# A change to a kernel

A Trainium2 kernel in Tile for eight cores. Each change is traced through the code before it is run; then its result is given, and at the end why.

## The inputs

From the reference program:

~~~python
D_MODEL = 1024
BATCH = 1
SEQ = 1024
DEPTH = 1
HEAD_DIM = 64
BLOCK_Q = 128
N_SB_HEADS = 4
DIL_PATTERNS = ((128, 1), (512, 4), (2048, 16))
N_DIL_GROUPS = len(DIL_PATTERNS)
N_DIL_HEADS = 4
N_FOX_HEADS = 4
N_DIFF_HEADS = 4
DIFF_QK_DIM = HEAD_DIM // 2
N_BRANCH = 4
BRANCH_WIDTH = 4 * HEAD_DIM
D_FF = 4 * D_MODEL
RMS_EPS = 1e-6
N_ALIBI = N_DIL_GROUPS * N_DIL_HEADS + N_DIFF_HEADS
SB_W = N_SB_HEADS * HEAD_DIM
DIL_W = N_DIL_GROUPS * N_DIL_HEADS * HEAD_DIM
FOX_W = N_FOX_HEADS * HEAD_DIM
DIFF_QK_W = N_DIFF_HEADS * 2 * DIFF_QK_DIM
DIFF_V_W = N_DIFF_HEADS * HEAD_DIM
GATE_W = N_BRANCH * D_MODEL
SPLIT_SIZES = (SB_W,) * 3 + (DIL_W,) * 3 + (FOX_W,) * 3 + (N_FOX_HEADS,) + (DIFF_QK_W, DIFF_QK_W, DIFF_V_W) + (GATE_W,)
D_IN = sum(SPLIT_SIZES)
SPLIT_OFFSETS = tuple(sum(SPLIT_SIZES[:i + 1]) for i in range(len(SPLIT_SIZES) - 1))
kernel_name = 'hybrid_gated_four_mixer_decoder'
_drawn_inputs = setup_float32
def setup_float32(seed: int = 0) -> dict:
    key = jax.random.key(0)
    ks = jax.random.split(key, 16)
    nrm = lambda k, shape, scale: jax.random.normal(k, shape, jnp.float32) * scale
    return {
        'x': nrm(ks[0], (BATCH, SEQ, D_MODEL), 1.0),
        'mix_norm_g': 1.0 + nrm(ks[1], (DEPTH, D_MODEL), 0.05),
        'w_in': nrm(ks[2], (DEPTH, D_MODEL, D_IN), D_MODEL ** -0.5),
        'b_forget': jax.random.uniform(ks[3], (DEPTH, N_FOX_HEADS), jnp.float32, 1.0, 4.0),
        'lambda_q1': nrm(ks[4], (DEPTH, DIFF_QK_DIM), 0.1),
        'lambda_k1': nrm(ks[5], (DEPTH, DIFF_QK_DIM), 0.1),
        'lambda_q2': nrm(ks[6], (DEPTH, DIFF_QK_DIM), 0.1),
        'lambda_k2': nrm(ks[7], (DEPTH, DIFF_QK_DIM), 0.1),
        'diff_norm_g': 1.0 + nrm(ks[8], (DEPTH, HEAD_DIM), 0.05),
        'w_branch': nrm(ks[9], (DEPTH, N_BRANCH, BRANCH_WIDTH, D_MODEL), BRANCH_WIDTH ** -0.5),
        'w_out': nrm(ks[10], (DEPTH, D_MODEL, D_MODEL), D_MODEL ** -0.5),
        'mlp_norm_g': 1.0 + nrm(ks[11], (DEPTH, D_MODEL), 0.05),
        'w_up': nrm(ks[12], (DEPTH, D_MODEL, D_FF), D_MODEL ** -0.5),
        'w_down': nrm(ks[13], (DEPTH, D_FF, D_MODEL), D_FF ** -0.5),
        'final_norm_g': 1.0 + nrm(ks[14], (D_MODEL,), 0.05),
    }
def setup_float32(seed=0):
    import zlib
    import numpy as np
    out = dict(_drawn_inputs(seed))
    spreads = {}
    factors = {'lambda_k1': 3.351, 'lambda_q2': 6.506, 'lambda_k2': 6.227, 'diff_norm_g': 2.957}
    for name, (base, spread) in spreads.items():
        noise = np.random.default_rng([zlib.crc32(name.encode()), seed]).standard_normal(out[name].shape)
        drawn = base * np.exp(spread * noise) if base else spread * noise
        out[name] = __import__('jax').numpy.asarray(drawn.astype(out[name].dtype))
    for name, factor in factors.items():
        out[name] = (out[name] * factor).astype(out[name].dtype)
    return out
def setup_inputs():
    return {k: jnp.asarray(v).astype(jnp.bfloat16) for k, v in setup_float32(0).items()}
~~~

## The kernel

This version passes the check below. Parts that the changes do not touch are left out, as marked.

~~~python
import numpy as np
import ml_dtypes
from concourse import mybir, bass
from concourse.replica_groups import get_dma_mask_from_physical, logical_to_physical_core_id
from concourse.libnrt import PhysicalAddress
AF = mybir.ActivationFunctionType
AL = mybir.AluOpType
AX = mybir.AxisListType
BF = mybir.dt.bfloat16
F32 = mybir.dt.float32
NEG = -1.0e30
KB = 1024
MASKS = ["Z0", "Z1", "Z2", "SC0", "Z3", "Z4", "Z5", "SC1", "TC0", "TC1", "ST0", "ST1", "SN0", "SN1",
         "D0S", "D0S_", "D0S__", "D0T", "D0T_", "D0T__", "D1Sp", "D1Sd", "D1Td", "D1Tp", "D2T", "D2S",
         "UGE", "UOX", "UXO", "MONE"]
MI = {n: i for i, n in enumerate(MASKS)}
def _bf(a):
    return np.asarray(a, dtype=np.float32).astype(ml_dtypes.bfloat16)
def _masks():
    out = np.zeros((2, 128, len(MASKS), 128), np.float32)
    a = np.arange(128)
    row, col = a[:, None], a[None, :]
    for r in range(2):
        def put(n, v):
            out[r, :, MI[n], :] = v
        def neg(ok):
            return np.where(ok, 0.0, NEG)
# ... lines 28 to 55 left out
def _pieces(v):
    v = np.asarray(v, np.float64)
    hi = v.astype(ml_dtypes.bfloat16).astype(np.float64)
    mid = (v - hi).astype(ml_dtypes.bfloat16).astype(np.float64)
    lo = (v - hi - mid).astype(ml_dtypes.bfloat16).astype(np.float64)
    return [hi, mid, lo]
# ... lines 62 to 85 left out
def _f32c():
    out = np.zeros((128, 132), np.float32)
    out[:, 0:128] = np.eye(128)
    out[0:4, 128:132] = np.triu(np.ones((4, 4)), 1)
    return out
def input_shard_spec():
    return {}
def kernel(tc, ins, outs):
    nc = tc.nc
    pe, act, dve, pool, sp = nc.tensor, nc.scalar, nc.vector, nc.gpsimd, nc.sync
    ET = mybir.EngineType
    GROUP = [list(range(8))]
# ... lines 98 to 105 left out
    DS = 32 ** -0.5
    with tc.sbuf_pool(name="cst", bufs=1) as cp, tc.sbuf_pool(name="main", bufs=1) as mp, \
            tc.psum_pool(name="ps", bufs=1) as pp:
        def bank(shape, dt=F32, name="T", tag="T"):
            return pp.tile(shape, dt, name=name, tag=tag, bufs={"T": 3, "O": 2, "gp": 1, "S": 2}[tag])
        def mt(shape, dt, name, off, bufs=1, tag=None):
            return mp.tile(shape, dt, name=name, tag=tag or name, bufs=bufs, offset=int(off * KB))
        xt = mt([128, 4, 1024], BF, "xt", 0)
        idt = cp.tile([128, 128], BF, name="idt")
        ident = idt[:]
        gT = cp.tile([128, 8], BF, name="gT")
        W = mt([128, 8, 14, 64], BF, "W", 16)
        WV = mt([128, 8, 257], BF, "WV", 30)
        WG = mt([128, 8, 768], BF, "WG", 42.25)
# ... lines 120 to 125 left out
        def xload(j):
            sp.dma_start(out=xt[:, j, :], in_=xv[bass.ds(pr, 1), j].rearrange("o i d -> (o i) d"))
        for j in range(2):
            xload(j)
        def wcol(dst, base):
            sp.dma_start(out=dst, in_=w_in[:, :, bass.ds(ph * 64 + base, 64)])
        for s, base in enumerate((512, 2304, 3584, 4356)):
# ... lines 133 to 139 left out
        QA = mt([128, 5, 512], BF, "QA", 74.25)
        SBQ = mt([64, 512], BF, "SBQ", 80.25)
        KA = mt([128, 8, 512], BF, "KA", 66.25)
        SBK = mt([64, 2, 512], BF, "SBK", 81.25)
        mk = cp.tile([128, len(MASKS), 128], BF, name="mk")
        def M(n, w=1):
            return mk[:, MI[n]:MI[n] + w, :].rearrange("p m c -> p (m c)")
# ... lines 147 to 156 left out
        bfg = cp.tile([128, 1], BF, name="bfg")
        sp.dma_start(out=bfg[:], in_=ins["b_forget"][0:1, bass.ds(ph, 1)].broadcast_to([128, 1]))
        fc = cp.tile([128, 132], F32, name="fc")
        sp.dma_start(out=fc[:], in_=c_f[:, :])
        identf, upper = fc[:, 0:128], fc[0:4, 128:132]
        ab = cp.tile([4, 2], F32, name="ab")
        sp.dma_start(out=ab[:], in_=c_ab[bass.ds(pr, 1)].rearrange("a o c -> (a o) c").broadcast_to([4, 2]))
        zero = cp.tile([128, 512], BF, name="zero")
# ... lines 165 to 167 left out
        def spin(n):
            for m in range(n):
                pe.matmul(bank([128, 512], name="spin", tag=("O", "gp")[m % 2])[:], lhsT=zero[:, 0:128], rhs=zero[:], start=True, stop=True)
        spin(14)
        mhalf = cp.tile([128, 8], F32, name="mhalf")
        pool.memset(mhalf[:], -0.5)
        warm = cp.tile([128, 1], F32, name="warm")
# ... lines 175 to 182 left out
        gF = cp.tile([128, 8], F32, name="gF")
        dve.tensor_copy(gF[:], gT[:])
        ss = cp.tile([128, 4], F32, name="ss")
        rs = cp.tile([128, 4], F32, name="rs")
        fl = cp.tile([128, 8], F32, name="fl")
        def square(t):
            sq = mt([128, 1024], BF, "sq", 120.75, bufs=2)
            act.activation(sq[:], xt[:, t, :], AF.Square, accum_out=ss[:, t:t + 1])
        def stat(t):
            dve.tensor_scalar(ss[:, t:t + 1], ss[:, t:t + 1], 1.0 / 1024, 1e-6, AL.mult, AL.add)
            pool.tensor_tensor(rs[:, t:t + 1], ss[:, t:t + 1], mhalf[:, 0:1], AL.pow)
        def scale(t):
            dve.tensor_scalar(xt[:, t, :], xt[:, t, :], rs[:, t:t + 1], None, AL.mult)
            ta = bank([128, 5, 128], BF, name="ta")
            tb = bank([128, 3, 128], BF, name="tb", tag="S")
            for k in range(8):
                pe.transpose(ta[:, k, :] if k < 5 else tb[:, k - 5, :], xt[:, t, k * 128:(k + 1) * 128], ident)
            return ta, tb
        def evac(t, tp):
            c = slice(t * 128, (t + 1) * 128)
            dve.tensor_tensor(hT[:, 0:5, c], tp[0][:], gT[:, 0:5].unsqueeze(2).broadcast_to([128, 5, 128]), AL.mult)
            for k in range(5, 8):
                act.activation(hT[:, k, c], tp[1][:, k - 5, :], AF.Copy, scale=gF[:, k:k + 1])
        def vproj(t):
            pv = bank([128, 257], name="pv", tag="O")
            for k in range(8):
                pe.matmul(pv[:], lhsT=hT[:, k, t * 128:(t + 1) * 128], rhs=WV[:, k, :],
                          start=k == 0, stop=k == 7)
            act.activation(Vt[:, t, :, 0:64], pv[:, 0:256].rearrange("p (m c) -> p m c", c=64), AF.Copy)
            act.activation(fl[:, t:t + 1], pv[:, 256:257], AF.Copy)
        tps = {}
        def khalf(ps, t0):
            c = slice(t0 * 128, t0 * 128 + 256)
            for k in range(8):
                pe.matmul(ps[:, c], lhsT=W[:, k, 2:4, :].rearrange("p s c -> p (s c)"), rhs=hT[:, k, c],
                          start=k == 0 and t0 == 0, stop=k == 7, skip_group_check=True)
# ... lines 219 to 241 left out
        def proj(slots, tag="T"):
            ps = bank([128, 512], name="pj", tag=tag)
            for k in range(8):
                pe.matmul(ps[:], lhsT=W[:, k, 2 * slots:2 * slots + 2, :].rearrange("p s c -> p (s c)"), rhs=hT[:, k, :],
                          start=k == 0, stop=k == 7)
            return ps
        def perm(ap, c):
            return ap.rearrange("p (m c) -> p c m", c=c)
        SBKf = SBK[:].rearrange("p a c -> p (a c)")
        KF = KA[:].rearrange("p s c -> p (s c)")
        spt = mt([128, 8, 512], BF, "spt", 88.75)
        def zstep(S):
            j0 = S % 4
            w = 512 - 128 * j0
            z = bank([128, 512], name="z", tag="O")
            pe.matmul(z[:, 0:w], lhsT=SBKf[:, S * 128:(S + 1) * 128], rhs=SBQ[:, j0 * 128:512], start=True, stop=True)
            s = spt[:, S, 0:w]
            act.activation(s, z[:, 0:w], AF.Softplus)
            pool.tensor_tensor(s[:, 0:128], s[:, 0:128], M(f"ST{S // 4}"), AL.mult)
        ps = kps
        act.activation(SBK[:, 0, :], ps[0:64, :], AF.Copy)
        act.activation(KA[0:64, 0, :], ps[64:128, :], AF.Copy)
        ps = proj(3, "S")
# ... lines 265 to 280 left out
        lamv = cp.tile([128, 4, 32], BF, name="lamv")
        for n, nm_ in enumerate(("lambda_q1", "lambda_k1", "lambda_q2", "lambda_k2")):
            sp.dma_start(out=lamv[:, n, :], in_=ins[nm_][0:1, :].broadcast_to([128, 32]))
        dg = cp.tile([128, 64], BF, name="dg")
        sp.dma_start(out=dg[:], in_=ins["diff_norm_g"][0:1, :].broadcast_to([128, 64]))
        g2T = cp.tile([128, 8], BF, name="g2T")
        sp.dma_start(out=g2T[:], in_=ins["mlp_norm_g"][0].rearrange("(k p) -> p k", p=128))
        xl = cp.tile([128, 1024], BF, name="xl")
        sp.dma_start(out=xl[:], in_=ins["x"][0, bass.ds(pid * 128, 128), :])
        nm = cp.tile([128, 6, 4], BF, name="nm")
        nmp = cp.tile([128, 3, 2, 2], BF, name="nmp")
        junk = cp.tile([128, 512], BF, name="junk")
        tm = cp.tile([128, 12], F32, name="tm")
        MZ = M("Z0", 8).rearrange("p (o c) -> p o c", o=2)
        def masked_max(out, scores, mask, init=3.0e38):
            n = [int(v) for v in scores.shape[1:]]
            jk = junk[:, 0:int(np.prod(n))]
            if len(n) == 2:
                jk = jk.rearrange("p (a b) -> p a b", a=n[0])
            dve.tensor_tensor_reduce(jk, scores, mask, -1.0, init, AL.add, AL.min, out)
        def maxrow(slot, tag="T"):
            mr = bank([1, 512], name="mr", tag=tag)
            for j in range(4):
                pe.matmul(mr[0:1, j * 128:(j + 1) * 128], lhsT=nm[:, slot, j:j + 1], rhs=ident, start=True, stop=True)
            return mr
        def smax_diff():
            for j in range(4):
                w = (j + 1) * 128
                m = MZ[:, :, 512 - w:512]
                for part in range(1 if j < 2 else 2):
                    tiles = [bank([128, 512], name="S", tag="S" if j in (0, 2) and part == 0 or j == 3 and part == 0 else "T") for c in range(2)]
                    for o in (range(2) if j < 2 else (part,)):
                        x0 = o * w if j < 2 else 0
                        for c in range(2):
                            rows = slice(64 * c, 64 * c + 36)
                            pe.matmul(tiles[c][:, x0:x0 + w], lhsT=QA[rows, 4, j * 128:(j + 1) * 128],
                                      rhs=KA[rows, 6 + o, 0:w], start=o == 0 or j >= 2, stop=o == 1 or j >= 2,
                                      skip_group_check=True)
                    for c in range(2):
                        t_, q_ = tm[:, 4 * c + j:4 * c + j + 1], nm[:, 1 + c, j:j + 1]
                        if j < 2:
                            masked_max(q_, tiles[c][:, 0:2 * w].rearrange("p (o c) -> p o c", o=2), m)
                        elif part == 0:
                            masked_max(t_, tiles[c][:, 0:w], m[:, 0])
                        else:
                            masked_max(q_, tiles[c][:, 0:w], m[:, 1], t_)
                    yield
        def setmax_diff():
            mrs = [maxrow(1), maxrow(2)]
            act.activation(QA[32:33, 4, :], mrs[0][0:1, :], AF.Copy)
            dve.tensor_copy(QA[96:97, 4, :], mrs[1][0:1, :])
        ps = proj(0)
        act.activation(SBQ[:], ps[0:64, :], AF.Copy, scale=0.125)
        act.activation(QA[0:64, 0, :], ps[64:128, :], AF.Copy, scale=0.125)
        ps = proj(2)
        act.activation(QA[0:64, 1, :], ps[0:64, :], AF.Copy, scale=0.125)
        dve.tensor_scalar(QA[0:32, 4, :], ps[64:96, :], DS, None, AL.mult)
        dve.tensor_scalar(QA[64:96, 4, :], ps[96:128, :], DS, None, AL.mult)
        zstep(0)
        zstep(1)
        ps = proj(4)
        dve.tensor_scalar(QA[0:64, 2, :].rearrange("p (c m) -> p c m", c=2), perm(ps[0:64, :], 2), 0.125, None, AL.mult)
        act.activation(QA[0:64, 3, :].rearrange("p (c m) -> p c m", c=8), perm(ps[64:128, :], 8), AF.Copy, scale=0.125)
        sdiff = smax_diff()
        next(sdiff)
        zstep(2)
        zstep(3)
        nbf = cp.tile([128, 1], F32, name="nbf")
        pool.tensor_scalar(nbf[:], bfg[:], -1.0, None, AL.mult)
        fsp = cp.tile([128, 8], F32, name="fsp")
        act.activation(fsp[:], fl[:], AF.Softplus, scale=-1.0, bias=nbf[:])
        ps = proj(5)
        dve.tensor_copy(KA[0:64, 4, :].rearrange("p (c m) -> p c m", c=2), perm(ps[0:64, :], 2))
        act.activation(KA[0:64, 5, :].rearrange("p (c m) -> p c m", c=8), perm(ps[64:128, :], 8), AF.Copy)
        next(sdiff)
        zstep(4)
        zstep(5)
        next(sdiff)
        ftp = bank([4, 2, 128], F32, name="ftp", tag="gp")
        for o in range(2):
            pe.matmul(ftp[:, o, :], lhsT=fsp[:, 4 * o:4 * o + 4], rhs=identf, start=True, stop=True)
        fo = cp.tile([4, 2, 128], F32, name="fo")
        fg = cp.tile([4, 128], F32, name="fg")
        fcum = cp.tile([4, 128], F32, name="fcum")
        fone = cp.tile([4, 128], F32, name="fone")
        pool.memset(fone[:], 1.0)
        dve.tensor_copy(fo[:], ftp[:])
        pool.tensor_tensor(fg[:], fo[:, 0, :], fo[:, 1, :], AL.add)
        dve.tensor_tensor_scan(fcum[:], fone[:], fg[:], 0.0, AL.mult, AL.add)
        ps = proj(6)
        VT = mt([128, 512], BF, "VT", 96.75)
        act.activation(VT[0:64, :].rearrange("p (c m) -> p c m", c=2), perm(ps[0:64, :], 2), AF.Copy)
        act.activation(VT[64:128, :].rearrange("p (c m) -> p c m", c=8), perm(ps[64:128, :], 8), AF.Copy)
        next(sdiff)
        zstep(6)
        zstep(7)
        foff = cp.tile([4, 1], F32, name="foff")
        cn = cp.tile([4, 2, 128], F32, name="cn")
        pc = cp.tile([4, 3, 2, 128], BF, name="pc")
        def cumulate():
            fof = bank([4, 1], name="fof")
            pe.matmul(fof[:], lhsT=upper, rhs=fcum[:, 127:128], start=True, stop=True)
            dve.tensor_copy(foff[:], fof[:])
            dve.tensor_scalar(fcum[:], fcum[:], foff[:], None, AL.add)
            for o in range(2):
                dve.scalar_tensor_tensor(cn[:, o, :], fo[:, 1 - o, :], ab[:, o:o + 1], fcum[:], AL.mult, AL.add)
            yield
            for n in range(3):
                act.activation(pc[:, n], cn[:], AF.Copy)
                if n < 2:
                    pool.tensor_tensor(cn[:], cn[:], pc[:, n], AL.subtract)
                for o in range(2):
                    sp.dma_start(out=KA[65 + n:66 + n, 2 * o, :].rearrange("p (j c) -> p j c", c=128), in_=pc[:, n, o, :])
                yield
        sp2 = mt([128, 768], BF, "sp2", 108.75)
        off2 = (None, 0, 384, 640)
        for j in range(1, 4):
            w = 512 - 128 * j
            pool.tensor_tensor(sp2[:, off2[j]:off2[j] + w], spt[:, j, 0:w], spt[:, 4 + j, 0:w], AL.add)
        wo = mt([128, 8, 1024], BF, "wo", 126.75)
        wov = ins["w_out"][0].rearrange("(k p) d -> p k d", p=128)
        sp.dma_start(out=wo[:, 0:4], in_=wov[:, 0:4])
        mrow = cp.tile([1, 512], F32, name="mrow")
        Y = mt([128, 4, 4, 64], BF, "Y", 118.75)
        rec = cp.tile([128, 4, 4], F32, name="rec")
        G = mt([128, 8, 6, 64], BF, "G", 102.75)
        def smax_dense(slot, ks):
            for j in range(4):
                w = (j + 1) * 128
                m = MZ[:, :, 512 - w:512]
                S = None
                for o in range(2):
                    if S is None or j >= 2:
                        S, c = bank([128, 512], name="S", tag="S"), 0
                    k0 = (ks + 2 * o) * 512
                    pe.matmul(S[:, c:c + w], lhsT=QA[0:71, slot, j * 128:(j + 1) * 128], rhs=KF[0:71, k0:k0 + w],
                              start=c == 0, stop=o == 1 or j >= 2, skip_group_check=True)
                    c += w
                    if j < 2:
                        if o == 1:
                            masked_max(nm[:, slot, j:j + 1], S[:, 0:c].rearrange("p (o c) -> p o c", o=2), m)
                    elif o == 0:
                        masked_max(tm[:, 8 + j:9 + j], S[:, 0:w], m[:, 0])
                    else:
                        masked_max(nm[:, slot, j:j + 1], S[:, 0:w], m[:, 1], tm[:, 8 + j:9 + j])
                    if j >= 2 or o == 1:
                        yield
        def setmax(slot):
            mr = maxrow(slot)
            act.activation(QA[64:65, slot, :], mr[0:1, :], AF.Copy)
        def smax_dil():
            for j in range(4):
                S = bank([128, 512], name="S", tag="S")
                f0 = 0 if j else 64
                view = S[:, 0:384].rearrange("p (o c) -> p o c", o=2)[:, :, f0:192]
                keys = KA[0:71, 1:4:2, :][:, :, max(0, 128 * j - 64):128 * j + 128]
                mask = M("D0S", 3).rearrange("p (o c) -> p o c", o=2)[:, :, f0:192]
                pe.matmul(view, lhsT=QA[0:71, 1, j * 128:(j + 1) * 128], rhs=keys, start=True, stop=False,
                          skip_group_check=True)
                pe.matmul(S[:, 384:512], lhsT=QA[0:71, 3, j * 128:(j + 1) * 128],
                          rhs=KA[0:71, 5, j * 128:(j + 1) * 128], start=False, stop=True, skip_group_check=True)
                masked_max(nm[:, 3, j:j + 1], view, mask)
                masked_max(nm[:, 5, j:j + 1], S[:, 384:512], M("D2S"))
                yield
                c, b = j // 2, j % 2
                w = (b + 1) * 128
                S = bank([128, 512], name="S", tag="S")
                pe.matmul(S[:, 0:w], lhsT=QA[0:71, 2, j * 128:(j + 1) * 128],
                          rhs=KA[0:71, 4, c * 256:c * 256 + w], start=True, stop=True)
                masked_max(nm[:, 4, j:j + 1], S[:, 0:w], M("D1Sp", 2)[:, 256 - w:256])
                yield
        def setmax_dil():
            m0, m1, m2 = maxrow(3), maxrow(4, "S"), maxrow(5, "S")
            act.activation(mrow[:], m0[0:1, :], AF.Copy)
            dve.tensor_tensor(mrow[:].rearrange("o (m c) -> o m c", c=2), mrow[:].rearrange("o (m c) -> o m c", c=2),
                              m1[0:1, :].rearrange("o (c m) -> o m c", c=2), AL.min)
            dve.tensor_tensor(mrow[:].rearrange("o (m c) -> o m c", c=8), mrow[:].rearrange("o (m c) -> o m c", c=8),
                              m2[0:1, :].rearrange("o (c m) -> o m c", c=8), AL.min)
            dve.tensor_copy(QA[64:65, 1, :], mrow[:])
            act.activation(QA[64:65, 2, :].rearrange("o (c m) -> o c m", c=2), perm(mrow[:], 2), AF.Copy)
            dve.tensor_copy(QA[64:65, 3, :].rearrange("o (c m) -> o c m", c=8), perm(mrow[:], 8))
        def newP():
            return mt([128, 512], BF, "PT", 96.75, bufs=6)
        def pv_dense(O, P, S, mix, n):
            j0 = S % 4
            for j in range(j0, 4):
                pe.matmul(O[:, j, 0:n], lhsT=P[:, (j - j0) * 128:(j - j0 + 1) * 128], rhs=Vt[:, S, mix, 0:n],
                          start=S == 0 and j == j0, stop=False, skip_group_check=True)
        pend = []
        def drain(n):
            while len(pend) > n:
                pend.pop(0)()
        def pipelined(order, score, value, done=None, lag=3):
            for S in order:
                P = score(S)
                pend.append(lambda S=S, P=P: value(S, P))
                if S == order[-1] and done is not None:
                    pend.append(done)
                drain(lag)
                yield
        def attn_dense(slot, ks, mix, O, done):
            def score(S):
                j0 = S % 4
                w = 512 - 128 * j0
                T = bank([128, 512])
                pe.matmul(T[:, 0:w], lhsT=KA[0:71, ks + 2 * (S // 4), j0 * 128:(j0 + 1) * 128],
                          rhs=QA[0:71, slot, j0 * 128:512], start=True, stop=False)
                pe.matmul(T[:, 0:128], lhsT=ident, rhs=M(f"TC{S // 4}"), start=False, stop=True)
                P = newP()
                act.activation(P[:, 0:w], T[:, 0:w], AF.Exp)
                return P
            return pipelined(range(8), score, lambda S, P: pv_dense(O(), P, S, mix, 65), done)
        def attn_diff(Os, done):
            def score(S):
                j0 = S % 4
                w = 512 - 128 * j0
                Ts = [bank([128, 512]) for c in range(2)]
                for c in range(2):
                    rows = slice(64 * c, 64 * c + 36)
                    pe.matmul(Ts[c][:, 0:w], lhsT=KA[rows, 6 + S // 4, j0 * 128:(j0 + 1) * 128],
                              rhs=QA[rows, 4, j0 * 128:512], start=True, stop=False)
                Ps = []
                for c in range(2):
                    pe.matmul(Ts[c][:, 0:128], lhsT=ident, rhs=M(f"TC{S // 4}"), start=False, stop=True)
                    P = newP()
                    act.activation(P[:, 0:w], Ts[c][:, 0:w], AF.Exp)
                    Ps.append(P)
                return Ps
            def value(S, Ps):
                for c in range(2):
                    pv_dense(Os[c](), Ps[c], S, 3, 65)
            return pipelined(range(8), score, value, done, 2)
        def attn_sb(O, done):
            def score(S):
                j0 = S % 4
                w = 512 - 128 * j0
                T = bank([128, 512])
                pe.matmul(T[:, 0:w], lhsT=SBKf[:, S * 128:(S + 1) * 128], rhs=SBQ[:, j0 * 128:512], start=True, stop=False)
                pe.matmul(T[:, 0:128], lhsT=ident, rhs=M(f"SN{S // 4}"), start=False, stop=False)
                o = S // 4
                for o2 in range(2):
                    tri = "UGE" if o2 == o else "UXO" if o == 0 else "UOX"
                    pe.matmul(T[:, 0:w], lhsT=M(tri), rhs=spt[:, 4 * o2 + j0, 0:w], start=False, stop=j0 == 3 and o2 == 1)
                for j2 in range(j0 + 1, 4):
                    w2 = 512 - 128 * j2
                    pe.matmul(T[:, (j2 - j0) * 128:w], lhsT=M("MONE"), rhs=sp2[:, off2[j2]:off2[j2] + w2],
                              start=False, stop=j2 == 3)
                P = newP()
                act.activation(P[:, 0:w], T[:, 0:w], AF.Exp)
                return P
            return pipelined((0, 4, 1, 5, 2, 6, 3, 7), score, lambda S, P: pv_dense(O(), P, S, 0, 64), done)
        def attn_dil(OD, done):
            def score0(S):
                j0, o = S % 4, S // 4
                w = 192 if j0 < 3 else 128
                T = bank([128, 512])
                pe.matmul(T[:, 0:w], lhsT=KA[0:71, 1 + 2 * o, j0 * 128:(j0 + 1) * 128],
                          rhs=QA[0:71, 1, j0 * 128:j0 * 128 + w], start=True, stop=True)
                dve.tensor_tensor(T[:, 0:w], T[:, 0:w], M("D0T", 3)[:, o * 192:o * 192 + w], AL.add)
                P = newP()
                act.activation(P[:, 0:w], T[:, 0:w], AF.Exp)
                return P
            def score1(b):
                w = 256 if b % 2 == 0 else 128
                T = bank([128, 512])
                pe.matmul(T[:, 0:w], lhsT=KA[0:71, 4, b * 128:(b + 1) * 128], rhs=QA[0:71, 2, b * 128:b * 128 + w],
                          start=True, stop=False, skip_group_check=True)
                pe.matmul(T[:, 256:384], lhsT=KA[0:71, 5, b * 128:(b + 1) * 128], rhs=QA[0:71, 3, b * 128:(b + 1) * 128],
                          start=False, stop=True, skip_group_check=True)
                P = newP()
                dst, src, cap = P[:, 0:384], T[:, 0:384], M("D1Td", 3)
                if w == 128:
                    dst, src = (v[:, 0:512].rearrange("p (a c) -> p a c", a=2)[:, :, 0:128] for v in (P, T))
                    cap = mk[:, MI["D1Td"]:MI["D1Td"] + 3:2, :]
                dve.tensor_tensor(src, src, cap, AL.add)
                act.activation(dst, src, AF.Exp)
                return P
            def value(s, P):
                D = OD()
                if s < 8:
                    j0 = s % 4
                    w = 192 if j0 < 3 else 128
                    pe.matmul(D[0:65, j0 * 128:j0 * 128 + w], lhsT=Vt[:, s, 1, 0:65], rhs=P[:, 0:w],
                              start=s == 0, stop=False, skip_group_check=True)
                    return
                b = s - 8
                c, mb = b // 2, b % 2
                w = 256 if mb == 0 else 128
                od1 = D[0:65, :].rearrange("v (m c) -> v c m", c=2)
                od2 = D[0:65, :].rearrange("v (m c) -> v c m", c=8)
                pe.matmul(od1[:, c, mb * 128:mb * 128 + w], lhsT=V12[:, 0, b, 0:65], rhs=P[:, 0:w],
                          start=False, stop=False, skip_group_check=True)
                pe.matmul(od2[:, 2 * b:2 * b + 2, :], lhsT=V12[:, 1, b, 0:65], rhs=P[:, 256:384],
                          start=False, stop=b == 3, skip_group_check=True)
            return pipelined(range(12), lambda s: score0(s) if s < 8 else score1(s - 8), value, done)
        def gates():
            for d in range(6):
                gp = bank([128, 512], name="gate", tag="O" if d == 1 else "gp")
                for k in range(8):
                    pe.matmul(gp[:], lhsT=WG[:, k, d * 128:(d + 1) * 128], rhs=hT[:, k, :], start=k == 0, stop=k == 7)
                    if k == 7:
                        act.activation(G[:, :, d, :], gp[:].rearrange("p (s i) -> p s i", s=8), AF.Tanh, scale=0.5)
                    if k % 2 == 1:
                        yield
        gate = gates()
        class Lazy:
            def __init__(self, shape, name, tag="O"):
                self.a, self.t = (shape, name, tag), None
            def __call__(self):
                if self.t is None:
                    self.t = bank(self.a[0], name=self.a[1], tag=self.a[2])
                return self.t
        def fill(n):
            for _ in range(n):
                next(gate, None)
        def run(main, sides, fills):
            for n, _ in enumerate(main):
                fill(int(fills[n]))
                for side in sides:
                    next(side, None)
            for side in sides:
                for _ in side:
                    pass
        def bc(ap):
            return ap.unsqueeze(2).broadcast_to([128, 4, 64])
        def smax_then_set(slot, ks):
            yield
            yield from smax_dense(slot, ks)
            setmax(slot)
            yield
        cum = cumulate()
        fill(1)
        next(cum)
        next(sdiff)
        next(cum)
        fill(1)
        next(sdiff)
        fill(3)
        for _ in cum:
            pass
        sp.dma_start(out=wo[:, 4:8], in_=wov[:, 4:8])
        wbr = mt([128, 2, 4, 1024], BF, "wbr", 142.75)
        wbv = ins["w_branch"][0].rearrange("(t u) (h c) d -> u c t h d", t=2, h=4)
        for u in range(2):
            for t in range(2):
                sp.dma_start(out=wbr[u * 64:(u + 1) * 64, t], in_=wbv[u, :, t])
        g3 = cp.tile([128, 1024], BF, name="g3")
        sp.dma_start(out=g3[:], in_=ins["final_norm_g"].rearrange("(o d) -> o d", o=1).broadcast_to([128, 1024]))
        wupv = ins["w_up"][0].rearrange("(k p) (f c) -> f p k c", p=128, c=512)
        wdnv = ins["w_down"][0].rearrange("(f q p) d -> f p q d", p=128, q=4)
        wup, wdn = [None] * 8, [None] * 8
        for f, off in ((5, 158.75), (6, 166.75), (0, 0), (1, 8), (2, 16), (3, 24), (4, 58.25)):
            wup[f] = mt([128, 8, 512], BF, f"wup{f}", off)
            sp.dma_start(out=wup[f][:], in_=wupv[f])
        vtp = bank([128, 4, 128], BF, name="vtp")
        for b in range(4):
            pe.transpose(vtp[:, b, :], VT[:, b * 128:(b + 1) * 128], ident)
        setmax_diff()
        act.activation(V12[:, 0, :, 0:64], vtp[:, :, 0:64], AF.Copy)
        act.activation(V12[:, 1, :, 0:64], vtp[:, :, 64:128], AF.Copy)
        fill(2)
        lp = cp.tile([128, 2, 32], F32, name="lp")
        pool.tensor_tensor(lp[:], lamv[:, 0:4:2, :], lamv[:, 1:4:2, :], AL.mult)
        ls = cp.tile([128, 2], F32, name="ls")
        dve.tensor_reduce(ls[:], lp[:], AX.X, AL.add)
        le = cp.tile([128, 2], F32, name="le")
        act.activation(le[:], ls[:], AF.Exp)
        nlam = cp.tile([128, 1], F32, name="nlam")
        pool.tensor_tensor(nlam[:], le[:, 1:2], le[:, 0:1], AL.subtract)
        pool.tensor_scalar(nlam[:], nlam[:], -0.2, None, AL.add)
        dg8 = cp.tile([128, 64], F32, name="dg8")
        pool.tensor_scalar(dg8[:], dg[:], 0.8, None, AL.mult)
        df = cp.tile([128, 4, 64], F32, name="df")
        df2 = cp.tile([128, 4, 64], F32, name="df2")
        dss = cp.tile([128, 4], F32, name="dss")
        O1 = Lazy([128, 4, 66], "O1")
        O2 = Lazy([128, 4, 66], "O2")
        OF = Lazy([128, 4, 66], "OF")
        OD = Lazy([66, 512], "OD", "gp")
        OS = Lazy([128, 4, 66], "OS")
        def done1():
            dve.reciprocal(rec[:, 0, :], O1()[:, :, 64])
            dve.tensor_tensor(df[:], O1()[:, :, 0:64], bc(rec[:, 0, :]), AL.mult)
        def done2():
            dve.reciprocal(rec[:, 1, :], O2()[:, :, 64])
            dve.tensor_scalar(rec[:, 1, :], rec[:, 1, :], nlam[:], None, AL.mult)
            dve.tensor_tensor(df2[:], O2()[:, :, 0:64], bc(rec[:, 1, :]), AL.mult)
        def diff_tail():
            dve.tensor_tensor(df[:], df[:], df2[:], AL.add)
            yield
            pool.tensor_tensor(df2[:], df[:], df[:], AL.mult)
            yield
            dve.tensor_reduce(dss[:], df2[:], AX.X, AL.add)
            dve.tensor_scalar(dss[:], dss[:], 1.0 / 64, 1e-6, AL.mult, AL.add)
            pool.tensor_tensor(dss[:], dss[:], mhalf[:, 0:4], AL.pow)
            yield
            dve.tensor_tensor(df[:], df[:], bc(dss[:]), AL.mult)
            yield
            dve.tensor_tensor(Y[:, :, 3, :], df[:], dg8[:].unsqueeze(1).broadcast_to([128, 4, 64]), AL.mult)
        def donef():
            dve.reciprocal(rec[:, 3, :], OF()[:, :, 64])
            dve.tensor_tensor(Y[:, :, 2, :], OF()[:, :, 0:64], bc(rec[:, 3, :]), AL.mult)
        odS = mt([65, 512], F32, "odS", 120.75)
        def doned():
            dve.tensor_copy(odS[:], OD()[0:65, :])
        def done12():
            done1()
            done2()
        run(attn_diff([O1, O2], done12), [smax_then_set(0, 0)], "11111111")
        fill(1)
        run(attn_dense(0, 0, 2, OF, donef), [smax_dil()], "11111111")
        fill(24)
        GR = mt([128, 8, 6, 64], BF, "GR", 110.75)
        with tc.collective(replica_groups=GROUP, shared_outs=[GR[:]], sems=1, stream="gate") as cc:
            inc = cc.remote_dma_broadcast_einops(GR[:], G[:], remote_sem=cc.sems[0], rearrange="R p S d i -> S p R d i")
            cc.wait_inc(cc.sems[0], inc, acquire=[GR[:]])
        G2 = mt([128, 8, 2, 64], BF, "G2", 42.25)
        GR2 = mt([128, 8, 2, 64], BF, "GR2", 116.75)
        def last_gates():
            for d in range(2):
                gp = bank([128, 512], name="gate", tag=("S", "T")[d])
                for k in range(8):
                    pe.matmul(gp[:], lhsT=WG2[:, k, d * 128:(d + 1) * 128], rhs=hT[:, k, :], start=k == 0, stop=k == 7)
                    if k == 7:
                        act.activation(G2[:, :, d, :], gp[:].rearrange("p (s i) -> p s i", s=8), AF.Tanh, scale=0.5)
                    if k % 2 == 1:
                        yield
        last = last_gates()
        yp = {}
        ysT = mt([128, 8, 2, 64], BF, "ysT", 122.75)
        def ytrans(t):
            yp[t] = bank([128, 512], BF, name="yp", tag="S")
            for j in range(4):
                pe.transpose(yp[t][:, j * 128:(j + 1) * 128], Y[:, j, 2 * t:2 * t + 2, :].rearrange("p u c -> p (u c)"), ident)
            dve.tensor_copy(ysT[:, :, t, :], yp[t][:].rearrange("p (s i) -> p s i", s=8))
        sb, dil, dtail = attn_sb(OS, None), attn_dil(OD, doned), diff_tail()
# ... lines 717 to 725 left out
        next(last)
        ot = bank([128, 4, 66], name="ot", tag="gp")
        for j in range(4):
            pe.transpose(ot[:, j, 0:65], odS[:, j * 128:(j + 1) * 128], identf[0:65, 0:65])
        dve.reciprocal(rec[:, 2, :], ot[:, :, 64])
        dve.tensor_tensor(Y[:, :, 1, :], ot[:, :, 0:64], bc(rec[:, 2, :]), AL.mult)
        drain(0)
        act.activation(Y[:, :, 0, :], OS()[:, :, 0:64], AF.Copy)
        next(last)
        ytrans(0)
# ... lines 736 to 741 left out
        spin(2)
        with tc.collective(replica_groups=GROUP, shared_outs=[GR2[:]], sems=1, stream="gate") as cc:
            inc = cc.remote_dma_broadcast_einops(GR2[:], G2[:], remote_sem=cc.sems[0], rearrange="R p S d i -> S p R d i")
            cc.wait_inc(cc.sems[0], inc, acquire=[GR2[:]])
        wup[7] = mt([128, 8, 512], BF, "wup7", 34.25)
        for f, off in ((0, 42.25), (1, 88.75), (2, 50.25), (3, 66.25), (4, 74.25), (5, 142.75), (6, 150.75), (7, 126.75)):
            wdn[f] = mt([128, 4, 1024], BF, f"wdn{f}", off)
            sp.dma_start(out=wdn[f][:], in_=wdnv[f])
            if f == 0:
                sp.dma_start(out=wup[7][:], in_=wupv[7])
        mT = [bank([128, 4, 128], name="mT", tag="S") for _ in range(2)]
        mS = mt([128, 8, 128], BF, "mS", 122.75)
        def branch(t, d0, nd, outs_):
            for d in range(nd):
                for h in range(4):
                    for u in range(2):
                        c = (d0 + d) * 128
                        o, first = outs_[u]
                        pe.matmul(o[:, :, d, :], lhsT=wbr[u * 64:(u + 1) * 64, t, h, c:c + 128],
                                  rhs=yr[u * 64:(u + 1) * 64, t, 2 * h:2 * h + 2, :],
                                  start=first and h == 0 and d == 0, stop=h == 3, skip_group_check=True)
        def gating(gate_, o, nd):
            gb = mt([128, 2, nd * 64], BF, f"gb{nd}", 96.75 if nd == 4 else 100.75, bufs=4)
            dve.scalar_tensor_tensor(gb[:], gate_.rearrange("p r d i -> p r (d i)"), 1.0,
                                     o.rearrange("p r d i -> p r (d i)"), AL.add, AL.mult)
            return gb
        def fold(n, d0, nd, gb, first):
            half, dd = d0 // 4, d0 % 4
            for r in range(2):
                pe.matmul(mT[half][:, dd:dd + nd, r:128:2], lhsT=ident, rhs=gb[:, r],
                          start=first and r == 0, stop=n == 3, skip_group_check=True)
            if n == 3:
                act.activation(mS[:, d0:d0 + nd, :], mT[half][:, dd:dd + nd, :], AF.Copy, scale=0.5)
        bA = [bank([128, 2, 4, 64], name="bp", tag="O" if n == 3 else "T") for n in range(4)]
        bB = [bank([128, 2, 2, 2, 64], name="bq", tag=("gp", "O")[u]) for u in range(2)]
        branch(0, 0, 4, [(bA[0], True), (bA[1], True)])
        gA = [gating(GR[:, 2 * n:2 * n + 2, 0:4, :], bA[n][:], 4) for n in range(2)]
        branch(1, 0, 4, [(bA[2], True), (bA[3], True)])
        gA += [gating(GR[:, 2 * n:2 * n + 2, 0:4, :], bA[n][:], 4) for n in range(2, 4)]
        for t in range(2):
            branch(t, 4, 2, [(bB[u][:, t], t == 0) for u in range(2)])
        bC = [bank([128, 2, 2, 2, 64], name="bq", tag="T") for u in range(2)]
        for t in range(2):
            branch(t, 6, 2, [(bC[u][:, t], t == 0) for u in range(2)])
        gB = [gating(GR[:, 2 * n:2 * n + 2, 4:6, :], bB[n % 2][:, n // 2], 2) for n in range(4)]
        for n in range(4):
            fold(n, 0, 4, gA[n], n == 0)
        for n in range(4):
            fold(n, 4, 2, gB[n], n == 0)
        gC = [gating(GR2[:, 2 * n:2 * n + 2, :, :], bC[n % 2][:, n // 2], 2) for n in range(4)]
        xo = [bank([128, 512], name="xo", tag=tg) for tg in ("T", "O")]
        def wout(half, ks):
            for k in ks:
                pe.matmul(xo[half][:], lhsT=mS[:, k, :], rhs=wo[:, k, half * 512:(half + 1) * 512],
                          start=k == 0, stop=k == 7)
        x1b = mt([128, 1024], BF, "x1b", 118.75)
        x1 = mt([128, 1024], F32, "x1", 110.75)
        h2T = mt([128, 8, 128], BF, "h2T", 120.75)
        st = cp.tile([128, 8], F32, name="st")
        scr = mt([128, 1024], BF, "scr", 100.75)
        def resid(half):
            c = slice(half * 512, half * 512 + 512)
            dve.tensor_tensor(x1b[:, c], xo[half][:], xl[:, c], AL.add)
        hps = {}
        def flip(half):
            hps[half] = hp = bank([128, 4, 128], BF, name="hp", tag=("gp", "S")[half])
            for k in range(4):
                pe.transpose(hp[:, k, :], x1b[:, (half * 4 + k) * 128:(half * 4 + k + 1) * 128], ident)
        def h2(half):
            k4 = slice(half * 4, half * 4 + 4)
            dve.tensor_tensor(h2T[:, k4, :], hps[half][:], g2T[:, k4].unsqueeze(2).broadcast_to([128, 4, 128]), AL.mult)
        ups = {}
        def up(f, ks):
            if f not in ups:
                ups[f] = bank([128, 4, 128], name="ups")
            for q in range(4):
                for k in ks:
                    pe.matmul(ups[f][:, q, :], lhsT=wup[f][:, k, q * 128:(q + 1) * 128], rhs=h2T[:, k, :],
                              start=k == 0 and q == 0, stop=k == 7 and q == 3, skip_group_check=True)
        wout(0, range(6))
        for n in range(4):
            fold(n, 6, 2, gC[n], False)
        wout(1, range(2))
        wout(0, range(6, 8))
# ... lines 826 to 834 left out
        up(1, range(4))
        for half in range(2):
            c = slice(half * 512, half * 512 + 512)
            dve.tensor_tensor(x1[:, c], xo[half][:], xl[:, c], AL.add)
            act.activation(scr[:, c], x1[:, c], AF.Square, accum_out=st[:, half:half + 1])
        dve.tensor_tensor(st[:, 2:3], st[:, 0:1], st[:, 1:2], AL.add)
        dve.tensor_scalar(st[:, 2:3], st[:, 2:3], 1.0 / 1024, 1e-6, AL.mult, AL.add)
        dve.reciprocal(st[:, 3:4], st[:, 2:3])
        aT = mt([128, 8, 4, 128], BF, "aT", 102.75)
        for f in range(8):
            up(f, range(4, 8) if f < 2 else range(8))
            rl = mt([128, 4, 128], BF, "rl", 98.75, bufs=2)
            act.activation(rl[:], ups[f][:], AF.Relu)
            dve.tensor_tensor(aT[:, f], rl[:], rl[:], AL.mult)
        chunks = [slice(0, 512), slice(512, 768), slice(768, 896), slice(896, 1024)]
        dn = [bank([128, c.stop - c.start], name="dn", tag=tg) for c, tg in zip(chunks, ("gp", "O", "O", "T"))]
        of = mt([128, 1024], BF, "of", 118.75, tag="x1b")
        og = mt([128, 8, 1024], BF, "og", 0)
        rso = cp.tile([128, 1], F32, name="rso")
        rsg = cp.tile([128, 8], F32, name="rsg")
        def down(n):
            c = chunks[n]
            for f in range(8):
                for q in range(4):
                    pe.matmul(dn[n][:], lhsT=aT[:, f, q, :], rhs=wdn[f][:, q, c],
                              start=f == 0 and q == 0, stop=f == 7 and q == 3)
            dve.scalar_tensor_tensor(x1[:, c], dn[n][:], st[:, 3:4], x1[:, c], AL.mult, AL.add)
            if n < 3:
                act.activation(scr[:, c], x1[:, c], AF.Square, accum_out=st[:, 4 + n:5 + n])
            else:
                dve.tensor_tensor_reduce(scr[:, c], x1[:, c], x1[:, c], 1.0 / 1024, st[:, 1:2], AL.mult, AL.add, st[:, 2:3])
            dve.tensor_tensor(of[:, c], x1[:, c], g3[:, c], AL.mult)
        with tc.collective(replica_groups=GROUP, shared_outs=[og[:], rsg[:]], sems=5) as cc:
            def arms():
                for arm in tc.SwitchCoreId([ET.Pool], n=512):
                    rank = arm.logical % 8
                    root = logical_to_physical_core_id(arm.logical - rank, arm.node_id_4)
                    pa = PhysicalAddress.from_phys(root, node_id=arm.node_id_4)
                    yield arm, rank, root, dict(pid=pa.pnc, routing_id=pa.rid,
                                                dma_engine_mask=get_dma_mask_from_physical(int(arm) % 128, root))
            for n in range(3):
                down(n)
            for arm, rank, root, to in arms():
                for n in range(3):
                    cc.remote_dma(og[:, rank, chunks[n]], of[:, chunks[n]], remote_sem=cc.sems[n], **to)
            dve.tensor_reduce(st[:, 0:1], st[:, 4:7], AX.X, AL.add)
            dve.tensor_scalar(st[:, 1:2], st[:, 0:1], 1.0 / 1024, 1e-6, AL.mult, AL.add)
            down(3)
            pool.tensor_tensor(rso[:], st[:, 2:3], mhalf[:, 0:1], AL.pow)
            for arm, rank, root, to in arms():
                cc.remote_dma(og[:, rank, chunks[3]], of[:, chunks[3]], remote_sem=cc.sems[3], **to)
# ... lines 886 to 902 left out
~~~

## The check

Each version is built for the chip and then run in the instruction-level simulator with its race detector on. The run must end, and the outputs must be finite and agree with the reference within bounds. A version can fail by a data race, a semaphore race, a deadlock, NaN or inf, wrong values, a read of memory that it has not written, or a refusal by the build. The simulator fills memory that was never written with NaN and refuses most reads of bytes that still belong to an earlier tile. Tile gives a tile its slot at its first write; tiles of one tag take their slots in the order in which the code first writes them, while other ready work may be reordered; a deadlock over slots is found when the kernel is built. The race detector takes semaphore waits and drains, with what follows from them, as order. Queue order serves between TensorE's matmuls and transposes, except in the row-tile case below; on another engine it does not order a compute instruction's write after an earlier compute instruction's read, whatever the distance. It also counts as data races, when nothing orders them, two engines on one PSUM bank and 32-partition quadrant, reads included; two matmuls from different row tiles of one tiling mode into one bank and quadrant; and two Pool instructions in which different Q7 cores both read or both write the same 16 partitions, the cores being counted from each operand's start partition. A wait on an engine's compute instruction covers its earlier compute instructions. Most reads of SBUF or PSUM bytes last written under another tensor's name are refused, padding included.

## Change 1, to the kernel above

~~~diff
--- before.py
+++ after.py
@@ -397,6 +397,10 @@
         for j in range(1, 4):
             w = 512 - 128 * j
             pool.tensor_tensor(sp2[:, off2[j]:off2[j] + w], spt[:, j, 0:w], spt[:, 4 + j, 0:w], AL.add)
+        for j in (2, 1):
+            nxt = sp2[:, off2[j + 1]:off2[j + 1] + 384 - 128 * j]
+            dst = sp2[:, off2[j] + 128:off2[j] + 512 - 128 * j]
+            pool.tensor_tensor(dst, dst, nxt, AL.add)
         wo = mt([128, 8, 1024], BF, "wo", 126.75)
         wov = ins["w_out"][0].rearrange("(k p) d -> p k d", p=128)
         sp.dma_start(out=wo[:, 0:4], in_=wov[:, 0:4])
@@ -521,10 +525,9 @@
                 for o2 in range(2):
                     tri = "UGE" if o2 == o else "UXO" if o == 0 else "UOX"
                     pe.matmul(T[:, 0:w], lhsT=M(tri), rhs=spt[:, 4 * o2 + j0, 0:w], start=False, stop=j0 == 3 and o2 == 1)
-                for j2 in range(j0 + 1, 4):
-                    w2 = 512 - 128 * j2
-                    pe.matmul(T[:, (j2 - j0) * 128:w], lhsT=M("MONE"), rhs=sp2[:, off2[j2]:off2[j2] + w2],
-                              start=False, stop=j2 == 3)
+                if j0 < 3:
+                    pe.matmul(T[:, 128:w], lhsT=M("MONE"), rhs=sp2[:, off2[j0 + 1]:off2[j0 + 1] + w - 128],
+                              start=False, stop=True)
                 P = newP()
                 act.activation(P[:, 0:w], T[:, 0:w], AF.Exp)
                 return P
@@ -533,7 +536,7 @@
             def score0(S):
                 j0, o = S % 4, S // 4
                 w = 192 if j0 < 3 else 128
-                T = bank([128, 512])
+                T = bank([128, 512], tag="ST"[S % 2])
                 pe.matmul(T[:, 0:w], lhsT=KA[0:71, 1 + 2 * o, j0 * 128:(j0 + 1) * 128],
                           rhs=QA[0:71, 1, j0 * 128:j0 * 128 + w], start=True, stop=True)
                 dve.tensor_tensor(T[:, 0:w], T[:, 0:w], M("D0T", 3)[:, o * 192:o * 192 + w], AL.add)
@@ -542,7 +545,7 @@
                 return P
             def score1(b):
                 w = 256 if b % 2 == 0 else 128
-                T = bank([128, 512])
+                T = bank([128, 512], tag="ST"[b % 2])
                 pe.matmul(T[:, 0:w], lhsT=KA[0:71, 4, b * 128:(b + 1) * 128], rhs=QA[0:71, 2, b * 128:b * 128 + w],
                           start=True, stop=False, skip_group_check=True)
                 pe.matmul(T[:, 256:384], lhsT=KA[0:71, 5, b * 128:(b + 1) * 128], rhs=QA[0:71, 3, b * 128:(b + 1) * 128],
@@ -575,7 +578,7 @@
             return pipelined(range(12), lambda s: score0(s) if s < 8 else score1(s - 8), value, done)
         def gates():
             for d in range(6):
-                gp = bank([128, 512], name="gate", tag="O" if d == 1 else "gp")
+                gp = bank([128, 512], name="gate", tag="O" if d in (1, 4) else "gp")
                 for k in range(8):
                     pe.matmul(gp[:], lhsT=WG[:, k, d * 128:(d + 1) * 128], rhs=hT[:, k, :], start=k == 0, stop=k == 7)
                     if k == 7:
@@ -595,9 +598,9 @@
                 next(gate, None)
         def run(main, sides, fills):
             for n, _ in enumerate(main):
-                fill(int(fills[n]))
                 for side in sides:
                     next(side, None)
+                fill(int(fills[n]))
             for side in sides:
                 for _ in side:
                     pass
@@ -635,10 +638,11 @@
         vtp = bank([128, 4, 128], BF, name="vtp")
         for b in range(4):
             pe.transpose(vtp[:, b, :], VT[:, b * 128:(b + 1) * 128], ident)
+        fill(3)
         setmax_diff()
         act.activation(V12[:, 0, :, 0:64], vtp[:, :, 0:64], AF.Copy)
         act.activation(V12[:, 1, :, 0:64], vtp[:, :, 64:128], AF.Copy)
-        fill(2)
+        fill(1)
         lp = cp.tile([128, 2, 32], F32, name="lp")
         pool.tensor_tensor(lp[:], lamv[:, 0:4:2, :], lamv[:, 1:4:2, :], AL.mult)
         ls = cp.tile([128, 2], F32, name="ls")
@@ -687,8 +691,7 @@
             done1()
             done2()
         run(attn_diff([O1, O2], done12), [smax_then_set(0, 0)], "11111111")
-        fill(1)
-        run(attn_dense(0, 0, 2, OF, donef), [smax_dil()], "11111111")
+        run(attn_dense(0, 0, 2, OF, donef), [smax_dil()], "11111110")
         fill(24)
         GR = mt([128, 8, 6, 64], BF, "GR", 110.75)
         with tc.collective(replica_groups=GROUP, shared_outs=[GR[:]], sems=1, stream="gate") as cc:
@@ -698,7 +701,7 @@
         GR2 = mt([128, 8, 2, 64], BF, "GR2", 116.75)
         def last_gates():
             for d in range(2):
-                gp = bank([128, 512], name="gate", tag=("S", "T")[d])
+                gp = bank([128, 512], name="gate", tag=("O", "T")[d])
                 for k in range(8):
                     pe.matmul(gp[:], lhsT=WG2[:, k, d * 128:(d + 1) * 128], rhs=hT[:, k, :], start=k == 0, stop=k == 7)
                     if k == 7:
@@ -771,7 +774,8 @@
                 pe.matmul(mT[half][:, dd:dd + nd, r:128:2], lhsT=ident, rhs=gb[:, r],
                           start=first and r == 0, stop=n == 3, skip_group_check=True)
             if n == 3:
-                act.activation(mS[:, d0:d0 + nd, :], mT[half][:, dd:dd + nd, :], AF.Copy, scale=0.5)
+                for e in range(0, nd, 2):
+                    act.activation(mS[:, d0 + e:d0 + e + 2, :], mT[half][:, dd + e:dd + e + 2, :], AF.Copy, scale=0.5)
         bA = [bank([128, 2, 4, 64], name="bp", tag="O" if n == 3 else "T") for n in range(4)]
         bB = [bank([128, 2, 2, 2, 64], name="bq", tag=("gp", "O")[u]) for u in range(2)]
         branch(0, 0, 4, [(bA[0], True), (bA[1], True)])
~~~

### Trace

1. The hunks in order.
   - Three-trip setup: two new Pool adds on `sp2`, in place, after its three first writes.
   - `attn_sb.score`: the `j2` loop of MONE matmuls becomes one matmul into `T[:, 128:w]`.
   - `score0`, `score1`: the tile tag alternates "S" and "T".
   - `gates`: `d == 4` moves from tag "gp" to "O".
   - `run`: sides step before `fill`.
   - `fill(3)` goes before `setmax_diff`, and the later `fill(2)` becomes `fill(1)`.
   - The `fill(1)` between the two runs is dropped, and the last fill of `attn_dense` becomes 0.
   - `last_gates`: d = 0 moves from "S" to "O".
   - `fold`: the evacuation is split in pairs of columns blocks.

2. `sp2` indices. `off2` = (None, 0, 384, 640).
   - j=2: `nxt` = sp2[640:640+128] = 640:768, `dst` = sp2[512:640]; both 128 wide.
   - j=1: `nxt` = sp2[384:640], `dst` = sp2[128:384]; both 256 wide.
   - Every byte read was written by the loop above it (0:384, 384:640, 640:768). `dst` and `nxt` are disjoint, and `dst` equals its first operand exactly.
   - Both operands are SBUF bf16, legal on Pool.
   - The j=1 trip reads 512:640, which the j=2 trip wrote. The Trainium skill's GPSIMD page warns that consecutive Pool instructions are no barrier between cores. Here all operands start at partition 0, so core k reads what core k wrote, and Tile sees the overlap as a dependency and adds the wait.

3. Does one matmul equal the removed loop? Call the old pieces s1, s2, s3. After the adds, piece 2 is s2 plus s3 on its last 128 columns. Piece 1 is s1 plus the new piece 2 shifted by 128.
   - j0=0: w=512, target T[:,128:512], rhs sp2[0:384]: s1 at 128:512, s2 at 256:512, s3 at 384:512, as the old loop gave.
   - j0=1: w=384, target 128:384, rhs sp2[384:640].
   - j0=2: w=256, target 128:256, rhs sp2[640:768].
   - j0=3: no MONE matmul, and `stop=j0 == 3 and o2 == 1` closes the group on the tri matmul. For j0<3 the MONE matmul carries the stop. `start=True` still stands on the first matmul only, so its bits are set over 0:w and the rest add.

4. Is the additional bf16 rounding harmful? The first 128 columns of every piece are untouched. A query in block j with a key in block j-1 sees only those. The rounded columns serve keys at least one full block of each parity away, where 256 softplus values, around 0.7 each, already put the exponent near -180. A shift of a tenth there leaves a weight that is practically zero. The rounding closes as harmless.

5. `gates` step count. Each gate takes four `next` calls. Calls before the diff runs: 1+1+3 = 5, then 3 and 1.
   - Steps 1–4: d=0 (gp); 5–8: d=1 (O), now complete before `setmax_diff`; 9: d=2 starts in gp.
   - `attn_diff` gives 10–17: d=2 ends at 12, d=3 is 13–16, and step 17 at n=7 starts d=4 in O.
   - `attn_dense` gives 18–24 at n=0..6: d=4 ends at n=2, and d=5 is 21–24.
   - Total 5+3+1+8+7 = 24 = 6·4, so `fill(24)` finds nothing and every part of G is written before the broadcast reads it.

6. Can d=4 deadlock over the two O slots? At n=7 of `attn_diff`, lag 2 leaves `pend` = [value(7), done12]; O1 and O2 hold both slots. The first matmul of d=4 precedes those two in code.
   - `attn_dense` n=0 drains nothing (3 entries, lag 3), n=1 pops value(7), n=2 pops done12, n=3 pops the first dense value, which first writes OF.
   - The O order is therefore O1, O2, gate 4, OF. Gate 4 waits for a release that needs value(7) and done12.
   - value(7) writes tiles that already have slots, and its two PT tiles were written by Exp before. done12 needs only O1, O2, `rec`, `nlam`, `df`, `df2`. None depends on gate 4.
   - These are ready work on existing tiles and may pass the blocked matmul; only first writes of one tag must keep their order. OF waits for gate 4's first write, not the reverse. No cycle forms, though the stall is the tightest new spot.

7. gp with the new sequence: d=0, d=2, d=3, d=5, then OD. Each is read by its Tanh before the next is first written in code. That closes gp.

8. The `run` swap. `smax_then_set(0, 0)` needs 1 + (1+1+2+2) + 1 = 8 steps, and eight main trips provide them; `setmax(0)` still precedes `attn_dense`'s score reads of QA row 64. `smax_dil` yields 8 times. The gates share no SBUF output with the sides, so the swap changes only timing. `vtp`, then two `maxrow` tiles fit the three T slots, and `fill(3)` touches O only.

9. `attn_dil` tags. `"ST"[S % 2]` gives "S" for even and "T" for odd, both declared in `bank` with 2 and 3 slots, each one full bank. Each tile is freed by the Exp emitted in the same call. The S tiles of `setmax_dil` are read by ops emitted within that function. The run of `sb` and `dil` is among omitted lines, but no S tile's release in the printed code depends on a later S tile.
   P tiles keep their code order, and values are popped in order, so T, S and PT do not wait on each other in a circle.

10. `last_gates` d=0 in O. Other O tiles in that stretch are OF (freed by `donef`, queued in `pend` already) and OS. Where the first `next(last)` falls is left out. If it is before OS, OS needs only a slot beside it; if after, the gate takes OF's slot. The gate's own matmuls and Tanh use WG2, hT and G2, none waiting on OS. Afterwards `spin(2)`, `bA[3]` and `bB[1]` follow in O, and OS is freed by the Copy into Y. Neither placement forms a cycle.

11. `fold` split. nd=4: e=0,2 write mS 0:2 and 2:4; nd=2: e=0 alone, at d0=4 and d0=6. Sources `dd+e` are 0, 2 for half 0, then 0 and 2 for half 1. All eight blocks of mS are written before `wout` reads them: blocks 0:6 before `wout(0, range(6))`, and 6:8 before `wout(0, range(6, 8))`. `wout(1, range(2))` needs 0:2. ScalarE reading mT[1] before TensorE writes other columns of its bank is ordered by Tile's bank tracking, as the PSUM rule on bank and quadrant demands.

12. Weighing. Index sums agree, the accumulation groups open and close properly, and the gates total 24. The riskiest new access is gate 4's first write in O while O1 and O2 are live; it is closed because value(7) and `done12` need nothing from gate 4 and may run ahead. Remaining doubt lies in the omitted run of `sb` and `dil`. The forecast is a pass.

Verdict before the run: it passes the check (chance of passing: 82 in 100).

### Result

The version deadlocked.

~~~text
concourse.bass_interp.DeadlockException: Deadlock detected!
Tile gate_3875 (needed by I-3876, InstMatmult from kernel.py::583) is waiting for a slot of tag 'O' of pool 'ps' (bufs=2); all of that tag's slots are held by O1_3750, O2_3755.
If the tiles on a line above must be live at the same time, raise bufs= for their tag or give some of them another tag.
Core 0, ins I-3877, InstMatmult from kernel.py::583 deadlocked waiting for instruction I-3876, InstMatmult from kernel.py::583 to start in instruction I-3877
Core 0, ins I-3879, InstMatmult from kernel.py::490 deadlocked waiting for instruction I-3877, InstMatmult from kernel.py::583 to start in instruction I-3879
Core 0, ins I-3880, InstMatmult from kernel.py::492 deadlocked waiting for instruction I-3879, InstMatmult from kernel.py::490 to start in instruction I-3880
Core 0, ins I-3882, InstActivation from kernel.py::494 deadlocked waiting for instruction I-3879, InstMatmult from kernel.py::490 to complete in instruction I-3882
Core 0, ins I-3882, InstActivation from kernel.py::494 deadlocked waiting for instruction I-3880, InstMatmult from kernel.py::492 to complete in instruction I-3882
Core 0, ins I-3884, InstMatmult from kernel.py::442 deadlocked waiting for instruction I-3880, InstMatmult from kernel.py::492 to start in instruction I-3884
Core 0, ins I-3885, InstMatmult from kernel.py::444 deadlocked waiting for instruction I-3884, InstMatmult from kernel.py::442 to start in instruction I-3885
Core 0, ins I-3886, InstCustomDveAnt from kernel.py::300 deadlocked waiting for instruction I-3884, InstMatmult from kernel.py::442 to complete in instruction I-3886
Core 0, ins I-3886, InstCustomDveAnt from kernel.py::300 deadlocked waiting for instruction I-3885, InstMatmult from kernel.py::444 to complete in instruction I-3886
Core 0, ins I-3887, InstCustomDveAnt from kernel.py::300 deadlocked waiting for instruction I-3886, 
~~~

## Trying a fix

The message says that gate_3875 waits for a slot of tag 'O' (bufs=2), held by O1_3750 and O2_3755. Counting `fill` steps gives 5+3+1 = 9 before `attn_diff`; its trip n=7 takes step 17, the first write of gate d=4. By then `pend` still holds value(7) and `done12`, popped at n=1 and n=2 of `attn_dense`. The printed chain orders TensorE matmuls I-3877, I-3879, I-3880 and I-3884 behind I-3876, so value(7), written later still, cannot pass as step 6 assumed, and `done12` never frees O1 or O2. The output is cut after I-3886. The line that set it off is `"O" if d in (1, 4)`. A repair needs a slot freed by work already issued: gp, which Tanh of d=3 frees. Moving the fills would rebalance several trips instead.

~~~diff
--- before.py
+++ after.py
@@ -579,5 +579,5 @@
         def gates():
             for d in range(6):
-                gp = bank([128, 512], name="gate", tag="O" if d in (1, 4) else "gp")
+                gp = bank([128, 512], name="gate", tag="O" if d == 1 else "gp")
                 for k in range(8):
                     pe.matmul(gp[:], lhsT=WG[:, k, d * 128:(d + 1) * 128], rhs=hT[:, k, :], start=k == 0, stop=k == 7)
~~~

The gp order becomes d=0, 2, 3, 4, 5, OD, and each gate's Tanh is emitted before the next first write. Tag O then runs gate 1, O1, O2, OF, with gate 1 finished before O1. Space and the total of 24 steps stay the same. The remaining risk is a fault hidden by this one, chiefly `last_gates` d=0 in O, or the S tiles of `attn_dil`, whose run is left out; both look likely to close. Chance of passing: 85 in 100.

The patched version passed the check.

The run confirms that gate 4 in gp ends the deadlock and that no further fault shows in the check; the patched version was not run on a chip. The patch cures the fault for the check. It gives up the move of gate 4 to O, so gate 4 waits for the Tanh of gate 3 and gate 5 for that of gate 4. The other hunks passed only together, so none is proven alone.

## Why change 1 failed

The deciding rule comes from the message: in this build, a TensorE matmul that waits for a slot also holds the TensorE matmuls queued to start behind it. A slot must therefore be freed by work that does not need a matmul placed after the waiting one.

Before the change, gate 4 also started ahead of `value(7)` and `done12`, on the first trip of `attn_dense`. Its tag was gp, whose last reader was the Tanh of gate 3, already emitted.

On a chip. The build stops while the instructions are being ordered, so no program exists and nothing reaches a chip.

The trace in hindsight. Step 6 found the place and order correctly, then closed it with "These are ready work on existing tiles and may pass the blocked matmul". That freedom was assumed for instructions of the same engine, although `value(7)` is made of `pe.matmul` calls in `pv_dense`. Following `pend` through `drain(lag)` while treating TensorE as one ordered stream shows the cycle.

Step 10's "Neither placement forms a cycle" rested on data dependencies alone and did not test the order on TensorE. The patched version keeps that `last_gates` tag and passes, so it was no fault. Step 12 ranked the right access as riskiest but repeated the unsupported closure.

To carry over. When a tile is moved to another pool tag and later TensorE work cannot pass a blocked matmul, as in this build, check that at least one of the tag's slots is free, or is freed by readers that need no matmul placed after the moved tile's first matmul. Deferred closures in a list such as `pend` are emitted where they are popped, and in this build later TensorE work did not pass the blocked matmul.
